# A change to a kernel

A Trainium2 kernel in Tile. Each change is traced through the code before it is run; then its result is given, and at the end why.

## The inputs

From the reference program:

~~~python
D_MODEL = 1024
BATCH = 1
SEQ = 1024
DEPTH = 2
GRID_W = 64
CTX_LEN = 256
MIX_WIDTH = D_MODEL
GROUP_WIDTH = MIX_WIDTH // 4
Q_BLOCK = 128
ROPE_BASE = 10000.0
EPS = 1e-6
MLA_HEADS = 4
MLA_NOPE = 64
MLA_ROPE = 32
MLA_V = GROUP_WIDTH // MLA_HEADS
MLA_Q_RANK = 192
MLA_KV_RANK = 128
GQA_HEADS = 4
GQA_KV_HEADS = 2
GQA_HEAD_DIM = GROUP_WIDTH // GQA_HEADS
SSM_GROUP = 16
SSM_GROUPS = GROUP_WIDTH // SSM_GROUP
SSM_STATE = 64
HY_WIDTH = GROUP_WIDTH
HY_ORDER = 2
HY_EMB = 33
HY_BANDS = (HY_EMB - 1) // 2
HY_HIDDEN = 64
HY_CONV = 3
HY_FAST_DECAY = 0.3
HY_SLOW_DECAY = 1.5
HY_DECAY_TARGET = 1e-2
MLA_COLS = MLA_Q_RANK + MLA_KV_RANK + MLA_ROPE + GROUP_WIDTH
GQA_COLS = (GQA_HEADS + 2 * GQA_KV_HEADS) * GQA_HEAD_DIM + GROUP_WIDTH
SSM_COLS = 2 * GROUP_WIDTH
HY_COLS = (HY_ORDER + 1) * HY_WIDTH + GROUP_WIDTH
IN_COLS = MLA_COLS + GQA_COLS + SSM_COLS + HY_COLS
kernel_name = 'hybrid_parallel_group_dit_block'
~~~

The reference program's inputs, by name, type and shape:

~~~text
x: float32 [1, 1024, 1024]
c: float32 [1, 1024]
ctx: float32 [1, 256, 1024]
c_ctx: float32 [1024]
w_mod: float32 [2, 1024, 3072]
b_mod: float32 [2, 3072]
g_pre: float32 [2, 1024]
g_post: float32 [2, 1024]
w_in: float32 [2, 1024, 2912]
w_out: float32 [2, 1024, 1024]
mla_g_cq: float32 [2, 192]
mla_w_uq: float32 [2, 192, 384]
mla_g_ckv: float32 [2, 128]
mla_w_ukv: float32 [2, 128, 512]
gqa_g_q: float32 [2, 64]
gqa_g_k: float32 [2, 64]
ssm_lambda_re: float32 [2, 2, 16, 64]
ssm_lambda_im: float32 [2, 2, 16, 64]
ssm_log_step: float32 [2, 2, 16]
ssm_b_re: float32 [2, 2, 16, 64, 16]
ssm_b_im: float32 [2, 2, 16, 64, 16]
ssm_c_re: float32 [2, 2, 16, 16, 64]
ssm_c_im: float32 [2, 2, 16, 16, 64]
ssm_d: float32 [2, 256]
ssm_glu_w: float32 [2, 256, 256]
ssm_glu_b: float32 [2, 256]
hy_conv_w: float32 [2, 3, 768]
hy_conv_b: float32 [2, 768]
hy_f_w1: float32 [2, 33, 64]
hy_f_b1: float32 [2, 64]
hy_f_freq1: float32 [2, 64]
hy_f_w2: float32 [2, 64, 64]
hy_f_b2: float32 [2, 64]
hy_f_freq2: float32 [2, 64]
hy_f_w3: float32 [2, 64, 1024]
hy_bias: float32 [2, 2, 256]
~~~

## The kernel

This version passes the check below. Parts that the changes do not touch are left out, as marked.

~~~python
import math
from contextlib import ExitStack
from functools import partial
import numpy as np
import concourse.bass as bass
import concourse.tile as tile
from concourse import mybir
from concourse._compat import with_exitstack
F32 = mybir.dt.float32
F32R = mybir.dt.float32r
I32 = mybir.dt.int32
AF = mybir.ActivationFunctionType
# ... lines 13 to 88 left out
def _layout(I):
# ... lines 90 to 115 left out
    L["w_qkv"] = blocks([cs[i * 128:(i + 1) * 128] for i in range(7)])
# ... lines 117 to 150 left out
class K:
    def __init__(self, tc, A, out):
        self.tc, self.nc, self.A, self.out = tc, tc.nc, A, out
# ... lines 154 to 157 left out
    def load(self, out, in_):
        out, in_ = (x.bitcast(F32) if x.dtype == F32R else x for x in (out, in_))
        return self.nc.sync.dma_start(out=out, in_=in_)
# ... lines 161 to 196 left out
    def setup(self, es):
# ... lines 198 to 201 left out
        self.dram = es.enter_context(tc.tile_pool(name="dram", bufs=1, space=DRAM))
# ... lines 203 to 226 left out
    def mod_block(self, l, P, blk):
        ps = self.f("mps")
        for k in range(8):
            hi, lo = self.wload(self.A["w_mod"][l, blk, :, k], [128, 512], *((self.wp, 2) if k % MA == MA - 1 else (P, MB)), (self.nc.vector, self.nc.gpsimd, self.nc.vector)[k % MC])
# ... lines 231 to 251 left out
    def mod_steps(self, P, feed, l, blk):
# ... lines 253 to 270 left out
    def mod_cols(self, l, P):
# ... lines 272 to 277 left out
        def put(blk, ms):
# ... lines 279 to 281 left out
            k = blk % 2 * 4
            dst = (shf if blk < 2 else scl)[:, k:k + 4, :]
            self.tt(dst, pt, bt[:, blk * 4:blk * 4 + 4].unsqueeze(2).to_broadcast([128, 4, 2]), ADD)
            if blk >= 2:
                self.stt(dst, dst, 1.0, gp[:, k:k + 4].unsqueeze(2).to_broadcast([128, 4, 2]), ADD, MUL)
        return scl, shf, put
    def modulation(self, l, P):
        scl, shf, put = self.mod_cols(l, P)
        for blk in range(4):
            put(blk, self.mod_block(l, P, blk))
        return scl, shf
    def mod_gates(self, l, steps):
        gD = self.mg = self.dram.tile([4, 1024], F32, name=f"modg{l}")
        for blk in range(2):
            for ms in steps(l, 4 + blk):
                if ms is not None:
                    self.later.append(partial(self.store, gD[:, blk * 512:(blk + 1) * 512], ms))
                yield
    def mod_next(self, l, steps, P):
        *self.mod, put = self.mod_cols(l, P)
        for blk in range(4):
            for ms in steps(l, blk):
                if ms is not None:
                    self.later.append(partial(put, blk, ms))
                yield
    def gate_rows(self, l, n, P, R):
        A = self.A
        self.gt = []
        for which in range(n):
            g = P.tile([128, 1024], F32, name=f"gt{which}")
            self.load(g, A["g_post"][l].partition_broadcast(128))
            self.gt.append(g)
            for h in (slice(0, 512), slice(512, 1024)):
                mg = R.tile([5, 512], F32, tag="owr", name="mg", bufs=4)
                self.load(mg[0:4, :], self.mg[:, h])
                self.load(mg[4:5, :], A["b_modg"][l][:, h])
                def put(which=which, g=g, h=h, mg=mg):
                    ps = self.f("gps")
                    self.mm(ps, self.sel[:, which:which + 1].to_broadcast([5, 128]), mg)
                    self.tt(g[:, h], ps, g[:, h], MUL)
                self.later.append(put)
                yield
    def load_x(self, dst, i):
        A = self.A
        if i < 8:
            self.load(dst, A["x"].rearrange("(c t) d -> t c d", t=8)[i])
        else:
            v = A["ctx"].rearrange("(c t) d -> t c d", t=8)
            for q in range(4):
                self.load(dst[q * 32:(q + 1) * 32, :], v[4 * (i - 8) + q])
    def xn_tile(self, P, xt, xn, junk):
        ss = P.tile([128, 1], F32, tag="ss", name="ss", bufs=3)
        self.act(junk, xt, AF.Square, accum_out=ss)
        rs = P.tile([128, 1], F32, tag="rs", name="rs", bufs=3)
        self.rsqrt(rs, ss, 1, 1.0 / 1024)
        self.ts(xn, xt, rs)
    def norm_cols(self, P, tiles, xns, scl, shf, hh, hl, hb=2):
        w = 0 if tiles[0] < 8 else 1
        n = 128 * len(tiles)
        c0 = tiles[0] * 128
        for k in range(0, 8, 2):
            ps = self.b1("xps").rearrange("p (k n) -> p k n", k=2)
            h = P.tile([128, 2, n], F32, tag="h32", name="h32", bufs=hb)
            for j in range(2):
                for q, xn in enumerate(xns):
                    self.tr(ps[:, j, q * 128:(q + 1) * 128], xn[:, (k + j) * 128:(k + j + 1) * 128])
            for j in range(2):
                a, b = scl[:, k + j, w:w + 1], shf[:, k + j, w:w + 1]
                if k % 4:
                    self.ts(h[:, j], ps[:, j], a, b)
                else:
                    self.act(h[:, j], ps[:, j], AF.Identity, scale=a, bias=b)
            hi = hh[:, k:k + 2, c0:c0 + n]
            self.nc.vector.tensor_copy(hi, h)
            self.lo(hl[:, k:k + 2, c0:c0 + n], h, hi, self.nc.gpsimd)
    def wload(self, src, shape, P, bufs, eng):
        raw = P.tile(shape, F32, tag="wraw", name="wraw", bufs=bufs)
        hi, lo = (self.wp.tile(shape, F32R, tag="w" + t, name="w" + t, bufs=4) for t in ("hi", "lo"))
        self.load(raw, src)
        self.nc.scalar.copy(hi, raw)
        self.lo(lo, raw, hi, eng)
        return hi, lo
    def wblock(self, src):
        w = [self.wload(src[:, h * 4:h * 4 + 4, :], [128, 4, 128], self.wp, 2, self.nc.gpsimd) for h in range(2)]
        return tuple(lambda k, i=i: w[k // 4][i][:, k % 4, :] for i in (0, 1))
    def inproj_cols(self, src, n, sink, step=512):
        hi, lo = self.wblock(src)
        c0 = 0
        while c0 < n:
            m = min(step if c0 else 512, n - c0)
            ps = self.f("ipc")
            c = slice(c0, c0 + m)
            for k in range(8):
                self.mm3(ps[:, :m], (hi(k), lo(k)), (self.hh[:, k, c], self.hl[:, k, c]), k == 0, k == 7)
            sink(ps, c0, m)
            c0 += m
    def inproj_raw(self, src, n, dst, P):
        def sink(ps, c0, m):
            o = P.tile([128, 512], F32, tag="ipo", name="ipo", bufs=3)
            self.nc.scalar.copy(o[:, :m], ps[:, :m])
# ... lines 382 to 389 stand in the diff
            self.store(self.qkvD[:, blk, c0:c0 + m], o[:, :m])
            if blk not in self.SUMS:
                return
            r, s, k, d = self.SUMS[blk]
            sq = P.tile([128, 512], F32, tag="ipo", name="sq", bufs=3)
            self.act(sq[:r, :m], ps[:r, :m], AF.Square)
            late.extend((sq, t) for t in range(m // 128))
            if m == 512:
                return
            nt = len(late)
            q = ps[:, 384:384 + nt * k].rearrange("p (t k) -> p t k", k=k)
            for i, (sq, t) in enumerate(late):
                self.mm(q[:, i], sq[:r, t * 128:t * 128 + 128], self.bsel[:r, s:s + k], i == 0, i == nt - 1)
            late.clear()
            i1 = (c0 + m) // 128
            dst = self.rs[:, i1 - nt:i1, d:d + k]
            if blk == 6:
# ... lines 407 to 413 stand in the diff
            self.act(th[:, :m], ps[:, :m], AF.Tanh, scale=0.5)
            self.stt(th[:, :m], th[:, :m], 1.0, ps[:, :m], ADD, MUL)
            self.store(self.gD[:, g, c0:c0 + m], th[:, :m])
        self.inproj_cols(self.A["w_col"][l, 8 + g], n, sink)
    def sin_layer(self, P, pss, fr, fb, n, h):
        a = P.tile([128, n], F32, tag="fdec", name="fa")
        for c, ps in pss:
            self.act(a[:, c], ps, AF.Identity, scale=fr, bias=fb)
        q = P.tile([128, n], F32, tag="hfilt", name="fq", bufs=2)
        self.ts(q, a, 1.0 / (2 * math.pi), MAGIC, MUL, ADD)
        self.ts(q, q, -MAGIC, None, ADD)
        c1 = 6.28125
        c2 = 0.0019350051879882812
        c3 = 2 * math.pi - c1 - c2
        for c in (c1, c2, c3):
            self.stt(a, q, -c, a, MUL, ADD)
        pi = 3.1415925
        self.ts(a, a, pi, -pi, ALU.min, ALU.max)
        self.act(h, a, AF.Sin)
        return h
    def half_dft8(self, P, A, B, dst, sub):
        W = 128
        tt, stt = self.tt, self.stt
        g = P.tile([128, 2, W], F32, tag="hg", name="hg")
        s = P.tile([128, 4, W], F32, tag="hs", name="hs")
        O = P.tile([128, 3, W], F32, tag="ho", name="ho")
        tt(g, A[:, 0:2], A[:, 2:4], ADD)
        tt(s[:, 1:4:2], A[:, 0:2], A[:, 2:4], SUB)
        tt(dst[:, 0, :], g[:, 0, :], g[:, 1, :], ADD)
        tt(dst[:, 4, :], g[:, 0, :], g[:, 1, :], SUB)
        stt(s[:, 0, :], s[:, 3, :], R2, B[:, 0, :], MUL, ADD)
        stt(s[:, 2, :], s[:, 3, :], -R2, B[:, 0, :], MUL, ADD)
        tt(O[:, 1, :], B[:, 1, :], B[:, 3, :], SUB)
        f = g[:, 0]
        tt(f, B[:, 1, :], B[:, 3, :], ADD)
        stt(O[:, 0, :], f, R2, B[:, 2, :], MUL, ADD)
        stt(O[:, 2, :], f, R2, B[:, 2, :], MUL, SUB)
        a, b = (SUB, ADD) if sub else (ADD, SUB)
        tt(dst[:, 1:4, :], s[:, 0:3], O, a)
        tt(dst[:, 7:4:-1, :], s[:, 0:3], O, b)
    def filters(self, l, P, ctx):
        nc, A = self.nc, self.A
        nz = 640 if ctx else 512
        zz = P.tile([66, nz], F32, tag="hfilt", name="zz", bufs=2)
        self.load(zz, A["z"][:, :nz])
        w1 = P.tile([66, 128], F32, name="fw1")
        w2 = P.tile([128, 128], F32, name="fw2")
        w3 = P.tile([128, 1024], F32, name="fw3")
        nc.vector.memset(w1, 0.0)
        nc.vector.memset(w2, 0.0)
        par = P.tile([128, 4], F32, name="fpar")
        self.load(par, A["f_par"][l])
        for th in range(2):
            q = slice(th * 64, th * 64 + 64)
            self.load(w1[th * 33:th * 33 + 33, q], A["f_w1"][l])
            self.load(w2[q, q], A["f_w2"][l])
        fb = P.tile([128, 2], F32, name="fb")
        self.tt(fb, par[:, 0:2], par[:, 2:4], MUL)
        raw = P.tile([128, 1024], F32, tag="hfilt", name="fw3r", bufs=2)
        for th in range(2):
            self.load(raw[th * 64:th * 64 + 64, :], A["f_w3"][l])
        w3v, raw = (x.rearrange("p (o d x c) -> p o d x c", o=2, d=2, x=2) for x in (w3, raw))
        for d, op in enumerate((ADD, SUB)):
            self.tt(w3v[:, :, d], raw[:, :, 0], raw[:, :, 1], op)
        bias = P.tile([128, 4], F32, name="hbias")
        self.load(bias, A["hy_bias"][l].rearrange("p o h -> p (o h)"))
        ff = P.tile([128, 2, 8, 128], F32, tag="fdft", name="fff")
        self.load(ff, A["dftf"])
        nf = P.tile([128, 2, 4, 128], F32, name="fnf")
        self.ts(nf, ff[:, :, 4:8], -1.0)
        h = zz
        for i, w in enumerate((w1, w2)):
            pss = []
            for c in (slice(0, 512), slice(512, nz))[:1 + ctx]:
                ps = self.a("fps")[:, :c.stop - c.start]
                self.mm(ps, w, h[:, c])
                pss.append((c, ps))
            h = P.tile([128, nz], F32, tag=("kt", "fh")[i], name="fh")
            self.sin_layer(P, pss, par[:, 2 + i:3 + i], fb[:, i:i + 1], nz, h)
            yield
        out = []
        for kind in range(1 + ctx):
# ... lines 496 to 503 left out
            def build(hf, o):
# ... lines 505 to 509 left out
                for q in range(0, nt, 2):
                    for ks in ((0,), (1,)) if kind else ((0, 1),):
                        ps = self.a("hps").rearrange("p (k d c) -> p k d c", k=2, d=2)[:, :len(ks)]
                        for x, k in enumerate(ks):
                            th, c0 = (k, 512) if kind else divmod((q + k) * 128, 512)
                            r = slice(th * 64, th * 64 + 64)
                            self.mm(ps[:, x], h[r, c0:c0 + 128], w3v[r, o, :, hf, :])
                        e = slice(q + ks[0], q + ks[-1] + 1)
# ... lines 518 to 538 left out
                p0, d0 = pp[0:1, 0, :], dd[0:1, 0, :]
                self.tt(d0, p0, d0, ADD)
# ... lines 541 to 543 left out
                self.tt(p0, d0, br[0:1, :128], ADD)
# ... lines 545 to 627 left out
    def short_conv(self, out, x, cw, cb, n):
        self.act(out, x, AF.Identity, scale=cw[:, 1:2], bias=cb)
        for tap, o, y in ((0, (slice(1, 8), slice(0, n)), (slice(0, 7), slice(0, n))),
                          (0, (slice(0, 1), slice(1, n)), (slice(7, 8), slice(0, n - 1))),
                          (2, (slice(0, 7), slice(0, n)), (slice(1, 8), slice(0, n))),
                          (2, (slice(7, 8), slice(0, n - 1)), (slice(0, 1), slice(1, n)))):
# ... lines 634 to 646 left out
    def long_conv(self, P, src, kd, last, sink):
# ... lines 648 to 665 left out
        gens = [spectrum(slice(i, i + self.HW)) for i in range(0, 128, self.HW)]
# ... lines 667 to 671 left out
        for h in range(2):
# ... lines 673 to 681 left out
            sink(h, po)
            yield
        yield
    def hyena(self, l, P, hyD, kD, sc):
# ... lines 686 to 691 left out
        for hf in range(2):
# ... lines 693 to 709 left out
            def gate(x):
                def sink(h, po):
                    t = slice(h * 4, h * 4 + 4)
                    self.tt(x[:, t], po, x[:, t], MUL)
                return sink
# ... lines 715 to 777 left out
        nc, A = self.nc, self.A
# ... lines 779 to 945 left out
    def ssm_tables(self, l, P, poles):
        nc, A = self.nc, self.A
# ... lines 948 to 955 left out
        for d in range(2):
            r = slice(d * 64, d * 64 + 64)
# ... lines 958 to 964 left out
        for gc in range(4):
            gs = slice(gc * G, gc * G + G)
# ... lines 967 to 1015 left out
        for x, tag in enumerate(("sE", "sF")):
            gx = slice(x * 8, x * 8 + 8)
# ... lines 1018 to 1025 left out
    def ssm(self, l, P, uD, yD, tabs, ctx):
# ... lines 1027 to 1034 left out
        def readout(gc):
            gs = slice(gc * G, gc * G + G)
# ... lines 1037 to 1043 left out
        for x in range(2):
            gx = slice(x * 8, x * 8 + 8)
            src = uD[:, x].rearrange("(g h) n -> h g n", h=16)
            for t in range(8):
                r = slice(t * 16, t * 16 + 16)
                self.load(U[r, gx, 32:160], src[:, :, t * 128:t * 128 + 128])
                self.load(U[r, gx, 0:32], src[:, :, 1024 + t * 32:1056 + t * 32])
        def drive(gc):
            gs = slice(gc * G, gc * G + G)
# ... lines 1053 to 1068 left out
        def scan(gc, tb, D, rt):
# ... lines 1070 to 1082 left out
            f, b = slice(0, 64), slice(64, 128)
# ... lines 1084 to 1092 left out
        def read(gc, V, Fm, mt):
            gs = slice(gc * G, gc * G + G)
# ... lines 1095 to 1101 left out
            if gc % 4 == 3:
                x = gc // 4
                gx = slice(x * 8, x * 8 + 8)
                dst = yD[:, x].rearrange("(g h) n -> h g n", h=16)
                for t in range(8):
                    r = slice(t * 16, t * 16 + 16)
# ... lines 1108 to 1121 left out
    def ssm_finish(self, l, P, uD, yD, ctx):
        nc, A = self.nc, self.A
# ... lines 1124 to 1129 left out
        dd = P.tile([128, 2], F32, name="sdd")
        self.load(dd, A["ssm_d"][l])
        for c0 in range(0, N, 256):
            n = min(256, N - c0)
            c = slice(c0, c0 + n)
            z = P.tile([128, 2, 256], F32, tag="sz", name="sz")[:, :, :n]
            for hf in range(2):
                y = P.tile([128, 256], F32, tag="sgy", name="sgy", bufs=2)[:, :n]
                g = P.tile([128, 256], F32, tag="sgg", name="sgg", bufs=2)[:, :n]
                self.load(y, yD[:, hf, c])
                self.load(g, uD[:, hf, c])
                self.stt(y, g, dd[:, hf:hf + 1], y, MUL, ADD)
                self.act(g, y, AF.Square)
                self.ts(g, g, 0.044715, 1.0, MUL, ADD)
                self.tt(g, g, y, MUL)
                self.act(g, g, AF.Tanh, scale=0.7978845608028654)
                self.stt(z[:, hf], g, 1.0, y, ADD, MUL)
                yield
            for hf in range(2):
                cs = slice(hf * 128, hf * 128 + 128)
                ps = self.b1("sglu")[:, :n]
                for k in range(2):
                    self.mm(ps, gw[:, k, cs], z[:, k], k == 0, k == 1)
                th = P.tile([128, 256], F32, tag="sth", name="sth", bufs=2)[:, :n]
                self.act(th, ps, AF.Tanh, scale=0.25, bias=gb[:, hf:hf + 1])
                self.stt(th, th, 1.0, z[:, hf], ADD, MUL)
                self.store(self.mixD[:, 4 + hf, c], th)
                yield
    CHUNKS = ((0, 256), (256, 256), (512, 256), (768, 256), (1024, 256))
    def split(self, P, ps, tag, bufs=3):
        r, n = ps.shape
        t = P.tile([128, 2, 256], F32R, tag=tag, name="sp", bufs=bufs)[:r, :, :n]
        self.nc.scalar.copy(t[:, 0], ps)
        self.lo(t[:, 1], ps, t[:, 0])
        return t
    def put_v(self, P, dst, i, v, nh):
        m = 4 // nh
        t = P.tile([128, 4, 128], F32R, tag="pv", name="pv", bufs=2).rearrange("p (m h) d -> p m h d", m=m)
        self.nc.scalar.copy(t[:, :, :, 0:64], v)
        self.lo(t[:, :, :, 64:128], v, t[:, :, :, 0:64])
        for a in range(m):
            self.store(dst[:, i + a, :, 0:128], t[:, a])
            self.store(dst[:, i + a, :, 128:192], t[:, a, :, 0:64])
    def split_w(self, W, src, shape, name):
        hi = W.tile(shape, F32R, name=name + "h")
        lo = W.tile(shape, F32R, name=name + "l")
        raw = W.tile([128, shape[1]], F32, tag="pv", name="swr", bufs=2)
        self.load(raw, src)
        self.nc.scalar.copy(hi, raw)
        self.lo(lo, raw, hi, self.nc.gpsimd)
        return hi, lo
    def prep(self, l, W, nq):
        nc, A = self.nc, self.A
        def dram(nm, shape):
            return self.dram.tile(shape, F32, name=f"{nm}{l}")
        self.gP, self.gV = dram("gP", [3, 128, 2, 1280]), dram("gV", [128, 10, 2, 192])
        self.mQ, self.mK = dram("mQ", [2, 128, 2, 1280]), dram("mK", [2, 128, 2, 1280])
        self.mS, self.mR = dram("mS", [128, 2, 1280]), dram("mR", [32, 2, 1280])
        self.mV = dram("mV", [128, 10, 4, 192])
        self.nrs = self.cp.tile([128, 10, 8], F32, tag="nrs", name="nrs")
        def const(nm, shape, src):
            t = W.tile(shape, F32, name=nm)
            self.load(t, src)
            return t
        eps = const("eps", [128, 8], A["eps"].partition_broadcast(128))
        g = const("gqk", [128, 2, 2], A["gqk"][l])
        gq, gk = const("mgq", [128, 2], A["g_cq"][l]), const("mgk", [128, 1], A["g_ckv"][l])
        uq = self.split_w(W, A["w_uq"][l, :128], [128, 512], "uq0")
        raw = W.tile([128, 512], F32, tag="pv", name="swr", bufs=2)
        self.load(raw, A["w_uq"][l, 128:])
        u1 = W.tile([128, 512], F32R, name="uq1")
        nc.scalar.copy(u1, raw)
        self.lo(u1[64:128], raw[64:128], u1[64:128], nc.gpsimd)
        uk = self.split_w(W, A["w_ukv"][l], [128, 512], "ukv")
        self.tt(self.rs, self.rs, eps.unsqueeze(1).to_broadcast([128, 10, 8]), ADD)
        self.tt(self.rs, self.rs, self.nhalf[:, 0:8].unsqueeze(1).to_broadcast([128, 10, 8]), ALU.pow, nc.gpsimd)
        self.ts(self.nrs, self.rs, -1.0)
        for c0, n in self.CHUNKS:
            c = slice(c0, c0 + n)
            i0, nt = c0 // 128, n // 128
            lat, need_q = c0 < 1024, c0 < nq
            p0 = 0 if need_q else 2
            x = W.tile([128, 7, 256], F32, tag="px", name="px")
            self.load(x[:, p0:6], self.qkvD[:, p0:6, c])
            if need_q:
                for h in range(2):
                    self.load(x[h * 64:h * 64 + 64, 6], self.qkvD[0:64, 6, c])
            kr = W.tile([32, 2, 256], F32, tag="pkr", name="pkr")
            self.load(kr, self.qkvD[64:128, 6, c].rearrange("(s i) n -> i s n", s=2))
            if lat:
                y = W.tile([128, 3, 256], F32, tag="py", name="py")
                for s in range(4):
                    self.load(y[s * 32:s * 32 + 32, p0:], self.qkvD[(s ^ 1) * 32:(s ^ 1) * 32 + 32, p0:3, c])
                rg = W.tile([128, 2, 256], F32, tag="prg", name="prg")
                self.load(rg, A["rope"][:, 0:2, c])
                rp = W.tile([128, 2, 256], F32, tag="prg", name="prp")
                self.load(rp, A["rope"][:, 2:4, c])
            def temp():
                return W.tile([128, 256], F32, tag="pR", name="pR", bufs=2)
            def rotate(p):
                gi = p // 2
                R = temp()
                if not lat:
                    self.act(R, x[:, p], scale=g[:, 0, gi:gi + 1])
                    return R
                self.stt(R, x[:, p], g[:, 0, gi:gi + 1], rg[:, 0], MUL, MUL)
                self.stt(y[:, p], y[:, p], g[:, 1, gi:gi + 1], rg[:, 1], MUL, MUL)
                self.tt(R, R, y[:, p], ADD, nc.gpsimd)
                return R
            rT = W.tile([8, 256], F32, tag="prT", name="prT")[:, :n]
            ps = self.b("prt")[:8, :n]
            for j in range(nt):
                self.tr(ps[:, j * 128:j * 128 + 128], self.rs[:, i0 + j])
            nc.scalar.copy(rT, ps)
            bc = self.b("pbc").rearrange("p (i n) -> p i n", i=2)
            for h in range(2):
                self.mm(bc[h * 64:h * 64 + 64, 0], self.ident[:8, 4 + h:5 + h].to_broadcast([8, 64]), rT, True, False)
            self.mm(bc[:, 1], self.ident[:8, 7:8].to_broadcast([8, 128]), rT, False, True)
            self.stt(x[:, 5], x[:, 5], gk, bc[:, 1], MUL, MUL)
            t = self.split(W, x[:, 5], "mck", 1)
            CK = (t[:, 0], t[:, 1])
            CQ = []
            if need_q:
                for a in range(2):
                    v = x[:, 4 + 2 * a]
                    self.act(v, v, scale=gq[:, a:a + 1])
                    t = self.split(W, v, f"mcq{a}", 1)
                    CQ.append((t[:, 0], t[:, 1]))
            def up(ps, s):
                self.mm3(ps, (uq[0][:, s], uq[1][:, s]), CQ[0], True, False)
                self.mm(ps, u1[:, s], CQ[1][0], False, False)
                self.mm(ps, u1[:64, s], CQ[1][1][:64], False, True)
            R = rotate(2)
            self.tt(R, R, bc[:, 0], MUL)
            self.store(self.gP[2, :, :, c], self.split(W, R, "psp"))
            for p in range(2 if need_q else 0):
                self.store(self.gP[p, :, :, c], self.split(W, rotate(p), "psp"))
            for i in range(0, nt, 2):
                ps = self.b1("gv")[:, :256].rearrange("p (i c) -> p i c", i=2)
                for j in range(2):
                    self.tr(ps[:, j], x[:, 3, (i + j) * 128:(i + j + 1) * 128])
                self.put_v(W, self.gV, i0 + i, ps.rearrange("p i (h d) -> p i h d", h=2), 2)
            for i in range(nt):
                ps = self.b1("mv")[:, :256]
                t = slice(i * 128, i * 128 + 128)
                self.mm3(ps, (CK[0][:, t], CK[1][:, t]), (uk[0][:, 256:512], uk[1][:, 256:512]), True, True)
                self.put_v(W, self.mV, i0 + i, ps.rearrange("p (i h d) -> p i h d", i=1, h=4), 4)
            k0, k1 = kr[:, 0], kr[:, 1]
            if lat:
                self.tt(kr, kr, rp[:32], MUL, nc.gpsimd)
                self.tt(k0, k0, k1, ADD, nc.gpsimd)
            self.store(self.mR[:, :, c], self.split(W, k0, "psp"))
            for p in range(2):
                s = slice(p * 128, p * 128 + 128)
                ps = self.b("mkn")[:, :n]
                self.mm3(ps, (uk[0][:, s], uk[1][:, s]), CK, True, True)
                self.store(self.mK[p, :, :, c], self.split(W, ps, "psp"))
                if need_q:
                    ps = self.b1("mqn")[:, :n]
                    up(ps, s)
                    self.store(self.mQ[p, :, :, c], self.split(W, ps, "psp"))
            if need_q:
                pr = []
                for s in range(2 if lat else 1):
                    ps = (self.b, self.b1)[s]("mqr")[:, :n]
                    up(ps, slice(256 + s * 128, 384 + s * 128))
                    pr.append(ps)
# ... lines 1297 to 1305 left out
    def attention(self, l, pools, nq, side):
        nc = self.nc
        W, L, P = pools
# ... lines 1309 to 1351 left out
        def load_q(x):
# ... lines 1353 to 1356 left out
            if h == 0:
                c = slice(x["q"] * 256, x["q"] * 256 + 256)
# ... lines 1359 to 1399 left out
        def exp(qi, x):
# ... lines 1401 to 1403 left out
            b, rs = m[:, 4 + qi:5 + qi], scale(self.rs, x, qi)
            if x["lat"]:
                self.act(pt[:, 0:1024], x["S"][qi], AF.Exp, bias=b, scale=rs, accum_out=m[:, 6 + qi:7 + qi])
            self.act(pt[:, 1024:1280], x["cx"][:, qi, :], AF.Exp, bias=b, scale=rs, accum_out=m[:, 8 + qi:9 + qi])
# ... lines 1408 to 1443 left out
        def rows(x):
            return (slice(0, 64), slice(64, 128)) if x["h"] == 0 else (slice(64, 128), slice(0, 64))
# ... lines 1446 to 1492 left out
    def out_weights(self, l, P, R):
        wh = P.tile([128, 8, 1024], F32R, name="owh")
        wl = P.tile([128, 8, 1024], F32R, name="owl")
        halves = [(k, slice(h, h + 512)) for k in range(8) for h in (0, 512)]
# ... lines 1497 to 1503 left out
    def outproj(self, l, P, i, w, gt, getx, putx):
        nc = self.nc
        wh, wl = w
        c = slice(i * 128, i * 128 + 128)
# ... lines 1508 to 1519 left out
        for k in range(8):
            st, sp = k == 0, k == 7
            for a, b, s, p in ((mh, wh, st, False), (mh, wl, False, False), (ml, wh, False, sp)):
                for h in range(2):
                    hs = slice(h * 512, h * 512 + 512)
                    self.mm(ps[:, hs], a[:, k, :], b[:, k, hs], s, p)
        xt = P.tile([128, 1024], F32, tag="oxt", name="oxt")
        getx(xt, i)
        y = P.tile([128, 1024], F32, tag="oy", name="oy", bufs=4)
        ss = P.tile([128, 1], F32, tag="oss", name="oss", bufs=2)
        self.act(y, ps, AF.Square, accum_out=ss)
        rs = P.tile([128, 1], F32, tag="ors", name="ors", bufs=2)
        self.rsqrt(rs, ss, 1, 1.0 / 1024)
        self.stt(y, ps, rs, gt, MUL, MUL)
        self.tt(y, y, xt, ADD, nc.gpsimd)
        putx(y, i)
        return y, ps
def weave(*gens):
    out = [None] * len(gens)
    live = dict(enumerate(gens))
    while live:
        for i, g in list(live.items()):
            try:
                next(g)
            except StopIteration as e:
                out[i] = e.value
                del live[i]
    return out
LANES = "spfh", "hspf"
SCRIPT = "FTuuqhhhqqqqqqhhh", "Whhuuhqqqqqqqhhh"
@with_exitstack
def dit_kernel(ctx: ExitStack, tc: tile.TileContext, A, out):
    k = K(tc, A, out)
    k.setup(ctx)
    nc = tc.nc
    xD = k.dram.tile([128, 10, 1024], F32, name="xD")
    ot = out.rearrange("(c t) d -> t c d", t=8)
    hp = None
    for l in range(2):
        need = l == 0
        n = 1280 if need else 1024
        k.mixD = k.dram.tile([128, 8, 1280], F32, name=f"mixD{l}")
        k.gD = k.dram.tile([128, 8, 1280], F32, name=f"gD{l}")
        k.qkvD = k.dram.tile([128, 7, 1280], F32, name=f"qkvD{l}")
        uD = k.dram.tile([128, 2, 1280], F32, name=f"uD{l}")
        yD = k.dram.tile([128, 2, 1280], F32, name=f"yD{l}")
        hyD = k.dram.tile([128, 6, 1280], F32, name=f"hyD{l}")
        if l == 0:
            hp = ExitStack()
            H = hp.enter_context(k.pool("hp"))
            k.hh = H.tile([128, 8, 1280], F32R, name="hh")
            k.hl = H.tile([128, 8, 1280], F32R, name="hl")
        ws = ExitStack()
        k.wp = ws.enter_context(k.pool("wp", side="right"))
        px = ExitStack()
        k.psx = px.enter_context(tc.tile_pool(name="psx", bufs=1, space=PSUM))
        with k.pool("fil", side="right") as F, k.pool("pol") as Q:
            fil = k.filters(l, F, need)
            next(fil)
            mr = ExitStack()
            if l == 0:
                M = mr.enter_context(k.pool("mod"))
                with tc.high_priority(20000):
                    k.mod_setup(M)
                    scl, shf = k.modulation(0, M)
            with k.pool("polt") as P, tc.high_priority(20000):
                poles = k.ssm_poles(l, P, Q)
            if l == 0:
                with tc.high_priority(20000), k.pool("np") as P:
                    for g0 in range(0, 10, 2):
                        xns = []
                        for i in (g0, g0 + 1):
                            xt = P.tile([128, 1024], F32, tag="xt", name="xt", bufs=2)
                            k.load_x(xt, i)
                            xn = P.tile([128, 1024], F32, tag="xn", name="xn", bufs=3)
                            k.xn_tile(P, xt, xn, xn)
                            xns.append(xn)
                        k.norm_cols(P, (g0, g0 + 1), xns, scl, shf, k.hh, k.hl, 3)
            mr.close()
            tr = ExitStack()
# ... lines 1600 to 1605 stand in the diff
                try:
                    next(gens[c])
                except StopIteration as e:
                    done[c] = e.value
                    tr.close() if c == "t" else None
                return True
            def scan():
                with k.pool("ssm") as Q:
                    weave(k.ssm(l, Q, uD, yD, done["t"], need))
            blocks = dict.fromkeys("uqh", 0)
            for c in SCRIPT[l]:
                if c in blocks:
                    x = blocks[c]
                    blocks[c] += 1
# ... lines 1620 to 1626 stand in the diff
                    step(c)
                elif c in "FT":
                    while step(c.lower()):
                        pass
                elif c == "W":
                    while step("f") | step("t"):
                        pass
            kf = done["f"]
        with tc.high_priority(20000):
            hr = ExitStack()
            for c in LANES[l]:
                if c == "h":
                    weave(k.hyena(l, hr.enter_context(k.pool("hyp", side="right")), hyD, *kf[:2]))
                elif c == "s":
                    scan()
                elif c == "p":
                    with k.pool("pre") as Q:
                        k.prep(l, Q, n)
                else:
                    with k.pool("ssf") as R:
                        weave(k.ssm_finish(l, R, uD, yD, need))
                        if need:
                            with k.pool("hyc") as Q:
                                weave(k.hyena_ctx(l, Q, hyD, *kf[2:]))
            hr.close()
        for g in range(8):
            k.inproj_gate(l, g, n, k.wp)
        px.close()
        ws.close()
        hp.close()
        wo = ExitStack()
        k.ps2 = wo.enter_context(tc.tile_pool(name="ps2", bufs=2, space=PSUM))
        def side(R):
            with k.pool("ma", side="right") as M:
                gates, cols = [(l, 4), (l, 5)], [(1, b) for b in range(4)] if l == 0 else []
                steps = partial(k.mod_steps, M, k.mod_feed(M, gates + cols))
                yield from k.mod_gates(l, steps)
                if cols:
                    yield from k.mod_next(1, steps, M)
            O = wo.enter_context(k.pool("wo", side="right"))
            yield from k.out_weights(l, O, R)
            yield from k.gate_rows(l, 2 if need else 1, O, R)
        with k.pool("att") as W, k.pool("asl") as L, k.pool("ast") as P:
            k.attention(l, (W, L, P), n, side(W))
        w = k.wo
        if l == 0:
            hp = ExitStack()
            H = hp.enter_context(k.pool("hp"))
            k.hh = H.tile([128, 8, 1280], F32R, name="hh")
            k.hl = H.tile([128, 8, 1280], F32R, name="hl")
        with k.pool("op") as P:
            def getx(t, i):
                if l == 0:
                    k.load_x(t, i)
                else:
                    k.load(t, xD[:, i])
            def putx(t, i):
                k.store(xD[:, i] if l == 0 else ot[i], t)
            tiles = range(10 if need else 8)
            xns = []
            for i in tiles:
                y, ps = k.outproj(l, P, i, w, k.gt[i // 8], getx, putx)
                if i == tiles[-1]:
                    wo.close()
                if l == 0:
                    k.xn_tile(P, y, y, ps)
                    xns.append(y)
                    if len(xns) == 2:
                        k.norm_cols(P, (i - 1, i), xns, *k.mod, k.hh, k.hl)
                        xns = []
_OUTS = [((1, 1024, 1024), "float32")]
def kernel(**inputs):
    import concourse.bacc as _bacc
    from concourse.bass_utils import run_bass_kernel_spmd as _run
    nc = _bacc.Bacc("TRN2", target_bir_lowering=False, num_devices=1)
    arrays = {**_consts(), **_layout({n: np.asarray(a) for n, a in inputs.items()})}
    feeds, A = {}, {}
    for name, a in arrays.items():
        a = np.ascontiguousarray(a)
        feeds[f"in_{name}_dram"] = a
        A[name] = nc.dram_tensor(f"in_{name}_dram", a.shape, mybir.dt.from_np(a.dtype), kind="ExternalInput").ap()
# ... lines 1708 to 1713 left out
~~~

## The check

Each version is built for the chip and then run in the instruction-level simulator with its race detector on. The run must end, and the outputs must be finite and agree with the reference within bounds. A version can fail by a data race, a semaphore race, a deadlock, NaN or inf, wrong values, a read of memory that it has not written, or a refusal by the build. The simulator fills memory that was never written with NaN and refuses most reads of bytes that still belong to an earlier tile. Tile gives a tile its slot at its first write; tiles of one tag take their slots in the order in which the code first writes them, while other ready work may be reordered; a deadlock over slots is found when the kernel is built.

## Change 1, to the kernel above

~~~diff
--- before.py
+++ after.py
@@ -382,8 +382,9 @@
             self.store(dst[:, c0:c0 + m], o[:, :m])
         self.inproj_cols(src, n, sink)
     SUMS = {0: (128, 0, 2, 0), 1: (128, 0, 2, 2), 2: (128, 2, 2, 4), 4: (128, 4, 1, 6), 6: (64, 4, 1, 6), 5: (128, 5, 1, 7)}
-    def inproj_qkv(self, l, blk, P):
+    def inproj_qkv(self, l, blk, n, P):
         late = []
+        n = n if blk in (0, 1, 4) else 1280
         def sink(ps, c0, m):
             o = P.tile([128, 512], F32, tag="ipo", name="ipo", bufs=3)
             self.nc.scalar.copy(o[:, :m], ps[:, :m])
@@ -407,7 +408,7 @@
                 self.tt(dst, q, dst, ADD)
             else:
                 self.nc.vector.tensor_copy(dst, q)
-        self.inproj_cols(self.A["w_qkv"][l, blk], 1280, sink, 384 if blk in self.SUMS else 512)
+        self.inproj_cols(self.A["w_qkv"][l, blk], n, sink, (384 if n == 1280 else 256) if blk in self.SUMS else 512)
     def inproj_gate(self, l, g, n, P):
         def sink(ps, c0, m):
             th = P.tile([128, 512], F32, tag="ipo", name="ipt", bufs=3)
@@ -1600,6 +1601,8 @@
             gens = {"f": fil, "t": k.ssm_tables(l, tr.enter_context(k.pool("tab")), poles)}
             done = {}
             k.rs = k.cp.tile([128, 10, 8], F32, tag="rs", name="rs")
+            if not need:
+                nc.vector.memset(k.rs, 1.0)
             def step(c):
                 if c in done:
                     return False
@@ -1620,7 +1623,7 @@
                 if c == "u":
                     k.inproj_raw(A["w_col"][l, x], 1280, uD[:, x], k.wp)
                 elif c == "q":
-                    k.inproj_qkv(l, x, k.wp)
+                    k.inproj_qkv(l, x, n, k.wp)
                 elif c == "h":
                     k.inproj_raw(A["w_col"][l, 2 + x], n, hyD[:, x], k.wp)
                 elif c in "ft":
~~~

### Trace

1. The diff, in order.
- `inproj_qkv` gains `n`, then sets `n = n if blk in (0, 1, 4) else 1280`. This touches the columns written to `qkvD[:, blk, :]` and the token tiles written to `rs`.
- The `inproj_cols` call takes `n` and, for blocks in `SUMS`, a step of 384 or 256. PSUM tile `ipc` and SBUF tag `ipo` are involved.
- For layer 1, `nc.vector.memset(k.rs, 1.0)` covers `[128, 10, 8]` in `cp`.
- The call site passes `n`, which is 1280 in layer 0 and 1024 in layer 1.

2. Layer 0 has n = 1280 for every block and, for blocks in `SUMS`, step 384. Their chunks are 512, 384, 384, as before, and the memset is skipped. Layer 0 is unchanged.

3. Layer 1, block 0: n = 1024, step 256. `min(step if c0 else 512, n - c0)` gives (0, 512), (512, 256), (768, 256). On the first trip `late` gains 4 entries and the sink returns. On the second it holds 6, so `q` is `ps[:, 384:396]` for k = 2, beyond the projected 256 columns and inside the 512-column bank. i1 = 768 / 128 = 6, so dst is `rs[:, 0:6, 0:2]`. On the last trip nt = 2 and i1 = 8, giving dst `rs[:, 6:8, 0:2]`. Tokens 0 to 7 are covered exactly.

4. Does the shorter chunk upset the `ipo` rotation? The order is o, sq, o, sq over three slots. The second `sq` takes the first `o` slot, whose store has no dependence on it. The held `sq` stays in its own slot until the sums. The number of tiles per trip is the same as with step 384, so no new slot cycle arises.

5. The sums matmuls start with `i == 0`, whose flag clears written-bits over the whole bank, per the Trainium skill's PSUM page. The projection group in that bank has already ended with k == 7, and its data stays readable. The later reads of `ps` are therefore unaffected by the bits.

6. Block 6 adds into column 6 with n = 1280: `self.tt(dst, q, dst, ADD)`. Its last trip is c0 = 896, tiles 7 to 9. Block 4 wrote only tiles 0 to 7 of that column. Who writes tiles 8 and 9 before this add? The memset gives them 1.0, so the add reads written bytes. Blocks 2 and 5 still cover all ten tiles in columns 4, 5 and 7, which the context keys need.

7. The memset is the first write of the layer 1 `rs`, ahead of the sums in program order. Tile orders the overlapping writes within the tile and makes the slot wait on the earlier tile's accessors. The operand is fp32 in SBUF on Vector, which is legal. `prep` then adds eps, takes `ALU.pow` with `nhalf`, and transposes all eight columns. Columns 0 to 3 and 6 of tiles 8 and 9 hold finite values, so the selecting matmuls meet no NaN through `rs`.

8. Next, the DRAM side. Block 4 in layer 1 stores only `self.store(self.qkvD[:, blk, c0:c0 + m], o[:, :m])` for columns 0 to 1023, and so do blocks 0 and 1. `qkvD` is the fresh tile `qkvD1`, of shape `[128, 7, 1280]`. Does any reader touch columns 1024 to 1279 of these blocks?

9. In `prep` with nq = 1024, the first chunk c0 = 0 has `need_q` true and p0 = 0, and a middle chunk c0 = 512 is the same; both read written columns. The last chunk c0 = 1024, n = 256 has `lat` false and `need_q` false, so p0 = 2. `self.load(x[:, p0:6], self.qkvD[:, p0:6, c])` then reads blocks 2, 3, 4 and 5. Blocks 0 and 1 are avoided; block 4 is included. Bytes `qkvD1[:, 4, 1024:1280]` have no writer under that name.

10. Is the loaded `x[:, 4]` used in that chunk? Its reader `v = x[:, 4 + 2 * a]` stands under `if need_q`, which is false. The printed arithmetic uses x planes 2, 3 and 5. The plane therefore enters no printed compute operand, and the outputs would probably be right. The DMA itself still reads 128 partitions by 256 floats that were never written.

11. Other readers: the `y` load needs `lat`, and the block 6 load into `x[.., 6]` needs `need_q`; `kr` reads block 6, which is written to 1280. These close.

12. Ranking: the `rs` handling, chunk arithmetic and slots hold. The load of block 4 in the last layer 1 chunk is certain on every schedule and comes before any output. The check counts a read of unwritten memory as a failure. The expected failure is that read; the remaining doubt is whether a dead plane filled by DMA is noticed, or is reported as NaN instead.

Verdict before the run: it reads memory that it has not written, or goes out of bounds (chance of passing: 20 in 100).

### Result

The version produced NaN or inf.

~~~text
NonfiniteError: qkvD1_11729 has 32768 nan elements, 25%
~~~

## Trying a fix

Step 9 found it: `qkvD1` is the layer 1 `qkvD`, read by `x[:, p0:6]` at c0 = 1024. Planes 2 to 5 make 128 × 4 × 256 = 131072 elements; unwritten plane 4 is 32768, the 25%. The dead plane should not be loaded.

~~~diff
--- before.py
+++ after.py
@@ -1212,5 +1212,6 @@
             p0 = 0 if need_q else 2
             x = W.tile([128, 7, 256], F32, tag="px", name="px")
-            self.load(x[:, p0:6], self.qkvD[:, p0:6, c])
+            for b in (slice(0, 6),) if need_q else (slice(2, 4), slice(5, 6)):
+                self.load(x[:, b], self.qkvD[:, b, c])
             if need_q:
                 for h in range(2):
~~~

Without queries, the loads name only planes 2, 3 and 5, all written to column 1280 and the only ones the printed arithmetic of that chunk uses. Chunks with `need_q` keep one load of planes 0 to 5. No tile or slot is added, only one DMA. The remaining risk is a left-out line, likely in attention, that depends on query statistics of tiles 8 and 9, now 1.0-based placeholders. Chance of passing: 90 in 100.

The patched version passed the check.

The run confirms that plane 4 was the only thing in the way: with planes 2, 3 and 5 loaded the check passes, though the patched version was not run on a chip. The patch cures the fault, since the read of unwritten bytes is gone. It gives up no overlap and no part of the change, and adds one DMA in one layer 1 chunk. Projecting block 4 to 1280 would also do, but takes back part of the change. The forecast's risk in attention is a guess at left-out lines; the pass shows no such failure.

## Why change 1 failed

The deciding rule comes from the check's text and the message: a DMA that copies NaN-filled bytes fails, even if nobody uses the copy. The kernel before the change was protected because it projected every block to column 1280. By the printed code a chip would copy stale DRAM bytes into a dead plane, so only the checker objects, and the patch spares a chip no more than a needless read. Neither version was run on a chip.

The trace in hindsight. The fault and its bytes were forecast correctly, but the trace ranked an unwritten-memory report first; the message reports NaN, the alternative left open in step 12. Steps 9 and 10 decided it and hold. The result settles step 12's doubt whether a dead plane filled by DMA is noticed. Step 10's claim that plane 4 goes unused rested on the printed lines, with part of `prep` left out; the patched version, which does not load it in that chunk, supports it. The memset, sums and `ipo` rotation of steps 3 to 7 also stand in the patched version.

To carry over. When a change shortens what is written to a DRAM tile for some blocks, check every load whose slice spans those blocks, including planes that no later instruction uses, because the simulator checks the DMA's source.
